# A change to a kernel

A Trainium2 kernel in raw Bass. Each change is traced through the code before it is run; then its result is given, and at the end why.

## The inputs

From the reference program:

~~~python
D_MODEL = 1024
BATCH = 1
SEQ = 1024
DEPTH = 2
DEC_BATCH = 8
DEC_SEQ = 16
PAST_LEN = 512
CHUNK = 64
Q_BLOCK = 128
HEAD_DIM = 64
N_HEADS = D_MODEL // 128
BR_W = N_HEADS * HEAD_DIM
H_A = N_HEADS
HD_A = HEAD_DIM
FORGET_BIAS = 3.0
H_B = N_HEADS
KV_B = max(1, N_HEADS // 4)
G_B = H_B // KV_B
HD_B = HEAD_DIM
WINDOW_B = 128
H_C = N_HEADS
NOPE_C = HEAD_DIM
ROPE_C = HEAD_DIM // 2
VHD_C = HEAD_DIM
Q_RANK = (3 * D_MODEL) // 8
KV_RANK = D_MODEL // 4
ROPE_THETA = 10000.0
LN_EPS = 1e-5
RMS_EPS = 1e-6
ALPHA = (2 * DEPTH) ** 0.25
BETA = (8 * DEPTH) ** -0.25
IN_SIZES = (BR_W, BR_W, BR_W, H_A, BR_W,
            H_B * HD_B, KV_B * HD_B, KV_B * HD_B, BR_W,
            Q_RANK, KV_RANK, ROPE_C, H_C * VHD_C,
            3 * D_MODEL)
IN_OFFSETS = tuple(int(o) for o in np.cumsum(IN_SIZES)[:-1])
N_IN = int(sum(IN_SIZES))
F32 = jnp.float32
kernel_name = 'hybrid_fox_swa_mla_streaming_step'
_drawn_inputs = setup_inputs
def setup_inputs(seed: int = 0) -> dict:
    key = jax.random.key(seed)
    ks = jax.random.split(key, 23)
    nrm = lambda k, shape, s: jax.random.normal(k, shape, F32) * s
    wb = min(WINDOW_B, PAST_LEN)
    return {
        'x_prompt': nrm(ks[0], (BATCH, SEQ, D_MODEL), 1.0),
        'x_sample': nrm(ks[1], (DEC_BATCH, DEC_SEQ, D_MODEL), 1.0),
        'cache_a_k': nrm(ks[2], (DEPTH, DEC_BATCH, PAST_LEN, H_A, HD_A), 1.0),
        'cache_a_v': nrm(ks[3], (DEPTH, DEC_BATCH, PAST_LEN, H_A, HD_A), 1.0),
        'cache_a_logf': jax.nn.log_sigmoid(FORGET_BIAS + nrm(ks[4], (DEPTH, DEC_BATCH, PAST_LEN, H_A), 1.0)),
        'cache_b_k': nrm(ks[5], (DEPTH, DEC_BATCH, wb, KV_B, HD_B), 1.0),
        'cache_b_v': nrm(ks[6], (DEPTH, DEC_BATCH, wb, KV_B, HD_B), 1.0),
        'cache_c_kv': nrm(ks[7], (DEPTH, DEC_BATCH, PAST_LEN, KV_RANK), 1.0),
        'cache_c_pe': nrm(ks[8], (DEPTH, DEC_BATCH, PAST_LEN, ROPE_C), 1.0),
        'ln_in_g': 1.0 + nrm(ks[9], (D_MODEL,), 0.02),
        'ln_in_b': nrm(ks[10], (D_MODEL,), 0.02),
        'w_in': nrm(ks[11], (DEPTH, D_MODEL, N_IN), D_MODEL ** -0.5),
        'b_f': FORGET_BIAS + nrm(ks[12], (DEPTH, H_A), 0.1),
        'w_uq': nrm(ks[13], (DEPTH, Q_RANK, H_C, NOPE_C + ROPE_C), Q_RANK ** -0.5),
        'w_uk': nrm(ks[14], (DEPTH, KV_RANK, H_C, NOPE_C), KV_RANK ** -0.5),
        'w_uv': nrm(ks[15], (DEPTH, KV_RANK, H_C, VHD_C), KV_RANK ** -0.5),
        'q_norm_g': 1.0 + nrm(ks[16], (DEPTH, Q_RANK), 0.02),
        'kv_norm_g': 1.0 + nrm(ks[17], (DEPTH, KV_RANK), 0.02),
        'sinks': nrm(ks[18], (DEPTH, H_B), 0.5),
        'w_br': nrm(ks[19], (DEPTH, 3, BR_W, D_MODEL), BETA * BR_W ** -0.5),
        'w_o': nrm(ks[20], (DEPTH, D_MODEL, D_MODEL), BETA * D_MODEL ** -0.5),
        'ln_g': 1.0 + nrm(ks[21], (DEPTH, D_MODEL), 0.02),
        'ln_b': nrm(ks[22], (DEPTH, D_MODEL), 0.02),
    }
def setup_inputs(seed=0):
    import zlib
    import numpy as np
    out = dict(_drawn_inputs(seed))
    spreads = {}
    factors = {'cache_a_k': 5.262,
     'cache_a_v': 4.029,
     'cache_a_logf': 8.0,
     'cache_c_kv': 8.0,
     'cache_c_pe': 8.0,
     'ln_in_g': 2.835,
     'ln_in_b': 2.719,
     'w_uq': 7.647,
     'w_uk': 8.0,
     'w_uv': 6.214,
     'q_norm_g': 8.0,
     'kv_norm_g': 2.956,
     'sinks': 29.176}
    for name, (base, spread) in spreads.items():
        noise = np.random.default_rng([zlib.crc32(name.encode()), seed]).standard_normal(out[name].shape)
        drawn = base * np.exp(spread * noise) if base else spread * noise
        out[name] = jnp.asarray(drawn.astype(out[name].dtype))
    for name, factor in factors.items():
        out[name] = (out[name] * factor).astype(out[name].dtype)
    return out
~~~

## The kernel

This version passes the check below. Parts that the changes do not touch are left out, as marked.

~~~python
from contextlib import ExitStack
import numpy as np
import concourse.bass as bass
from concourse import mybir
F32 = mybir.dt.float32
F32R = mybir.dt.float32r
BF16 = mybir.dt.bfloat16
ALU = mybir.AluOpType
ACT = mybir.ActivationFunctionType
AXX = mybir.AxisListType.X
ds = bass.ds
P = 128
D = 1024
DEPTH = 2
SEQ = 1024
NB, TS, PAST = 8, 16, 512
NT = SEQ // P + 1
PT = SEQ // P
TOK = NT * P
H, HD = 8, 64
# ... lines 21 to 23 left out
RP = 32
QR, KR = 384, 256
DC = HD + RP
ALPHA = float((2 * DEPTH) ** 0.25)
SCALE_C = float(DC ** -0.5)
LN_EPS, RMS_EPS = 1e-5, 1e-6
NEG = -1e30
FAR = -float(2 ** 100)
KT = D // P
# ... lines 33 to 47 left out
    of = lambda tiles, tokens: np.array([(tile == a) & tokens for a in tiles])
    stack = [np.ones((3, SEQ)),
             np.concatenate([of(range(PT), ~late), of(range(PT), late)]),
             FAR * np.concatenate([of(range(PT), late), of(range(-1, PT - 1), ~late)]),
             of(range(PT), ~late), FAR * of(range(PT), late)]
# ... lines 53 to 68 left out
class Chain:
    def __init__(self, eng, sem, base=0):
        self.eng, self.sem, self.base, self.n = eng, sem, base, 0
    def link(self, ins):
        ins.then_inc(self.sem, 1)
# ... lines 74 to 87 stand in the diff
        return [self.sem(f"{name}{i}") for i in range(n)]
    def end(self):
        self.nc.clear_and_free_semaphores(self.sems)
        self.nc.all_engine_barrier()
# ... lines 92 to 193 stand in the diff
    nc.vector.bn_aggr(mv[:, 0:2], st[:].rearrange("p a b -> p (a b)")).then_inc(var_ready, 1)
    dve.wait_ge(std_ready, t + 1)
# ... lines 196 to 198 left out
    nc.vector.tensor_tensor(x, x, gb[:, 1, :], ALU.add).then_inc(normed, 1)
GW = 256
EARLY_FILLS = 4
CHUNKS = [
# ... lines 203 to 208 left out
NCH = len(CHUNKS)
WIDTH = [sum(w for _, w in parts) for _, parts in CHUNKS]
SPANS = [slice(0, 512), slice(512, 1024), slice(PT * P, TOK)]
# ... lines 212 to 218 left out
STEPS = [(c, t) for c in range(NCH) for t in range(TILES[c])]
# ... lines 220 to 226 stand in the diff
    wh = ph.sb("wh", [P, 2, KT, 512], F32R)
    wl = ph.sb("wl", [P, 2, KT, 512], F32R)
# ... lines 229 to 231 left out
    tmp = ph.sb("tmp", [P, 512])
    ss = ph.sb("ss", [P, 4])
# ... lines 234 to 239 stand in the diff
    rope = flat[:, 0:NT * 128].rearrange("p (t c) -> p t c", t=NT)
# ... lines 241 to 243 left out
    x_loaded, x_taken = ph.ring("x_loaded", XA), ph.sem("x_taken")
# ... lines 245 to 247 left out
    wh_made, w_ready = ph.sem("wh_made"), ph.ring("w_ready", 2)
# ... lines 249 to 254 left out
    chain, achain = ph.sem("chain"), ph.sem("achain")
# ... lines 256 to 259 left out
        at = STEPS.index((c, t))
# ... lines 261 to 270 left out
        at = STEPS.index((c, t))
# ... lines 272 to 279 left out
        at = STEPS.index((c, t))
# ... lines 281 to 285 left out
        at = 0
        for col, w in CHUNKS[c][1]:
            eng.dma_start(raw[q][:, :, at:at + w], w_src[l, :, 2 * q:2 * q + 2, ds(col, w)]).then_inc(raw_loaded[q], 16)
            at += w
# ... lines 290 to 302 stand in the diff
                    return
                tile_turned(sp, i)
                h = HALF_OF[kind, t // 4]
# ... lines 306 to 322 stand in the diff
                        evacuated(sp, c, t)
                    for a, b, to in stores(c, t):
                        at = STEPS.index((c, t)) % 3
                        sp.dma_start(to(T, S, l, t), out[:, at, a:b]).then_inc(out_stored[at], 16)
                    if t % 2 == 1 and t < KT and c + 2 < NCH:
                        load_ahead(c + 2, t // 2)
            for j in range(3):
# ... lines 330 to 335 stand in the diff
                return (NCH - 2) + sum(len(parts) for _, parts in CHUNKS[NCH - 2:c + 1]) - came
            return c + 1 - came
# ... lines 338 to 343 stand in the diff
            nc.vector.tensor_tensor(wl[:, u, kt, 0:w], raw[kt // 2][:, kt % 2, 0:w],
                                    wh[:, u, kt, 0:w].bitcast(F32), ALU.subtract).then_inc(w_ready[u], 1)
        def take_turned(eng, copy, i, made):
# ... lines 347 to 351 left out
            copy(turned[:, h % 2, 0:blocks, (t % 4) * P:(t % 4 + 1) * P],
                 acc[:, 6 + i % 2, 0:blocks * P].rearrange("p (b n) -> p b n", b=blocks)).then_inc(made, 1)
        @block.gpsimd
        def _(pool):
            pool.wait_ge(x_taken, 2 * NT)
            for half in range(2):
                hi, lo = (C["gw0"][:, r, 4 * half:4 * half + 4] for r in range(2))
                pool.wait_ge(gw_loaded, 16 * (half + 1))
                nc.gpsimd.tensor_copy(hi, graw[half]).then_inc(gw_hi, 1)
                pool.wait_ge(gw_hi, half + 1)
                nc.gpsimd.tensor_tensor(lo, graw[half], hi.bitcast(F32), ALU.subtract).then_inc(gw_lo, 1)
            pool.wait_ge(gw_lo, 2)
# ... lines 364 to 370 stand in the diff
                    if n >= 4:
                        pe.wait_ge(xl_made, n - 3)
                    for j in range(4):
                        kt = 4 * g + j
                        mm = nc.tensor.transpose(acc[:, 4 + n % 4, j * P:(j + 1) * P],
                                                 xrow[:, t % XA, kt * P:(kt + 1) * P], C["ident"][:])
                    mm.then_inc(x_taken, 1)
# ... lines 378 to 388 left out
            def tile(c, t):
                u, w = c % 2, WIDTH[c]
                if t >= 3:
                    evacuated(pe, c, t - 3)
# ... lines 393 to 398 stand in the diff
                        bank = acc[:, 3 * u + t % 3, 0:n.stop - n.start]
                        hi, lo = (m[:, u, kt, b * P:(b + 1) * P] for m in (wh, wl))
                        mh, ml = (m[:, kt, n] for m in (xh, xl))
                    else:
                        bank = acc[:, 3 * u + t % 3, 0:w]
                        hi, lo = (m[:, kt, t * P:(t + 1) * P] for m in (xh, xl))
                        mh, ml = (m[:, u, kt, 0:w] for m in (wh, wl))
                    nc.tensor.matmul(bank, hi, mh, start=kt == 0, stop=False)
# ... lines 407 to 413 stand in the diff
                if c == 0:
                    pe.wait_ge(xl_made, 2 * (t + 1))
                elif t == 0:
                    pe.wait_ge(w_ready[c % 2], KT * (c // 2 + 1))
# ... lines 418 to 424 stand in the diff
                        turn(t + XA)
        @block.scalar
        def _(act):
            def x_high(t):
                for g in range(2):
                    n = 2 * t + g
                    act.wait_ge(x_taken, n + 1)
                    nc.scalar.activation(xh[:, 4 * g:4 * g + 4, t * P:(t + 1) * P],
                                         acc[:, 4 + n % 4, :].rearrange("p (j n) -> p j n", j=4),
# ... lines 434 to 452 stand in the diff
                    n = SPANS[TURNED_ROUND[t][1]]
                    n = n.stop - n.start
                    nc.scalar.activation(out[:, j, 0:n], bank[:, 0:n], ACT.Copy, scale=HD ** -0.5).then_inc(out_ready[u], 1)
# ... lines 456 to 459 left out
                elif kind in ("cq_bk", "bv_ckv"):
                    lat = bank[:, 0:QR] if kind == "cq_bk" else bank[:, 128:128 + KR]
# ... lines 462 to 466 left out
                    nc.scalar.activation(ss[:, j:j + 1], ss[:, j:j + 1], ACT.Sqrt, scale=1.0 / n,
                                         bias=C["eps"][:, 1:2]).then_inc(ss_ready, 1)
                i = turn_before(c, t)
# ... lines 470 to 478 stand in the diff
            def x_low(t):
                for g in range(2):
                    n = 2 * t + g
                    dve.wait_ge(xh_made, n + 1)
# ... lines 483 to 498 stand in the diff
                    nc.vector.tensor_tensor(o, bank, sig[:, j, :], ALU.mult).then_inc(out_ready[u], 1)
                elif kind == "bq":
# ... lines 501 to 504 left out
                    nc.vector.tensor_scalar(o, sig[:, j, :], HD ** -0.5, None, ALU.mult).then_inc(out_ready[u], 1)
# ... lines 506 to 513 left out
                elif kind == "bv_ckv":
# ... lines 515 to 522 left out
                    rotate(nc, ch, tmp, heads_of(o[:, 384:416], 1), heads_of(bank[:, 384:416], 1), ropec[:, t, :])\
                        .then_inc(out_ready[u], 1)
# ... lines 525 to 534 stand in the diff
def rotate(nc, ch, tmp, out, x, table):
    _, heads, width = x.shape
    half = width // 2
# ... lines 538 to 578 left out
    at = h if kind == "a" or x == "q" else h // G
# ... lines 580 to 589 left out
# ... lines 590 to 596 stand in the diff
# ... lines 597 to 603 left out
    RS, ON = 3, 4
# ... lines 605 to 610 left out
    tmp = ph.sb("tmp", [P, H * RP])
# ... lines 612 to 615 left out
    wq_loaded, wkv_loaded, rope_loaded, chain = (ph.sem(n) for n in ("wq_loaded", "wkv_loaded", "rope_loaded", "chain"))
# ... lines 617 to 621 left out
    made, act_out, dve_out = ph.sem("made"), ph.sem("act_out"), ph.sem("dve_out")
# ... lines 623 to 625 left out
    first_loaded = ph.sem("first_loaded")
# ... lines 627 to 667 left out
            def store(step):
                i = item_of(step)
                kind, *of = step
                item_out(sp, i)
                tile, w = out[:, i % ON, :], 512
                if kind == "v":
                    to = S["vc"][rows(of[0])]
                else:
                    b, g = of
                    w = SPANS[g].stop - SPANS[g].start
                    to = S[f"{kind[0]}cnT"][rows(b), SPANS[g]]
                sp.dma_start(to, tile[:, 0:w]).then_inc(out_stored[i % ON], 16)
# ... lines 680 to 726 left out
            def turn(t):
                u = t % RS
                pe.wait_ge(rows_loaded[u], 48 * (t // RS + 1) if t < PT else 48 * (t // RS) + 16)
                if t >= 1:
                    pe.wait_ge(ql_made, t)
                    pe.wait_ge(kl_made, t)
                for k in range(KQ):
                    mm = nc.tensor.transpose(tq[:, k * P:(k + 1) * P], ql[:, u, k * P:(k + 1) * P], C["ident"][:])
                if t < PT:
                    for k in range(KK):
                        nc.tensor.transpose(tk[:, k * P:(k + 1) * P], kl[:, u, k * P:(k + 1) * P], C["ident"][:])
                    mm = nc.tensor.transpose(tk[0:RP, KK * P:(KK + 1) * P], kp[:, u, :], C["ident"][:])
                mm.then_inc(t_made, 1)
# ... lines 740 to 748 left out
                nc.tensor.matmul(sums, C["tri"][:], z[:, 0:PT, :], start=True, stop=False)
                for t in range(PT - 1):
                    n = PT - 1 - t
                    mm = nc.tensor.matmul(sums[:, t + 1:PT, :], C["ones"][:], z[:, t:t + 1, :].to_broadcast([P, n, H]),
                                          start=False, stop=t == PT - 2)
# ... lines 754 to 794 left out
                    mm = nc.tensor.transpose(tp[:, b * P:(b + 1) * P], qpr[:, t % 2, b * P:(b + 1) * P], C["ident"][:])
# ... lines 796 to 931 left out
def attention_order():
# ... lines 933 to 955 left out
# ... lines 956 to 962 stand in the diff
# ... lines 963 to 969 left out
    xh, xl = C["xh"], C["xl"]
    graw, gout = ph.sb("graw", [P, KT // 2, GW]), ph.sb("gout", [P, GOUTS, GW])
    gw1 = ph.sb("gw1", [P, 2, KT, GW], F32R)
    raw_loaded, raw_free = ph.ring("raw_loaded", RAWS), ph.sem("raw_free")
    early_loaded = ph.sem("early_loaded")
    split_hi, split_low, split_done = ph.sem("split_hi"), ph.sem("split_low"), ph.sem("split_done")
# ... lines 976 to 982 left out
    chain = ph.sem("chain")
# ... lines 984 to 1029 left out
    LOW, UP = slice(0, HD), slice(HD, P)
    with nc.Block() as block:
# ... lines 1032 to 1055 left out
                sp.dma_start(tile[first:first + w, :, cols].bitcast(F32), S["stack"][at:at + w, :, cols])\
# ... lines 1057 to 1212 left out
                    mm = nc.tensor.matmul(ss[:, s, w - P:w], C["ident16"][:], C["mask_a"][:], start=False, stop=True,
                                          skip_group_check=True)
                mm.then_inc(s_made, 1)
            def turn(n, m):
                kind, at = UNITS[n][0], aside(n, m)
                pe.wait_ge(exp_ready, sub(n, m) + 1)
                for g, js in zip(groups["turn", n, m], copied_groups(kind, m // 2)):
                    bank_free(pe, g)
                    for j in js:
                        mm = nc.tensor.transpose(tr[:, g % 2, (j % 4) * P:(j % 4 + 1) * P], p[:, m % 2, at + j * P:at + (j + 1) * P],
                                                 C["ident"][:])
                    mm.then_inc(tr_made, 1)
# ... lines 1225 to 1245 left out
                nc.tensor.transpose(gate_at(n, a), sgr[:], C["ident"][:]).then_inc(sg_turned, 1)
# ... lines 1247 to 1275 left out
            def turn(n, m):
                if len(groups["turn", n, m]) == 2:
                    g = groups["turn", n, m][0]
                    act.wait_ge(tr_made, g + 1)
                    nc.scalar.activation(pt[:, m % 2, 0:512], tr[:, g % 2, :], ACT.Copy).then_inc(tr_taken[g % 2], 1)
# ... lines 1281 to 1306 left out
        def _(dve):
# ... lines 1308 to 1320 left out
                g, js = groups["turn", n, m][-1], copied_groups(kind, a)[-1]
# ... lines 1322 to 1347 left out
            for i, (x, u, half) in enumerate(AT_ONCE):
                of, hi, lo = halves(0, x, u, half)
                dve.wait_ge(first_hi, i + 1)
                to, part = (hi, UP) if x == "k" else (lo, LOW)
                nc.vector.tensor_tensor(to[part], of[part], hi[part].bitcast(F32), ALU.subtract).then_inc(first_lo, 1)
# ... lines 1353 to 1359 left out
    ph.end()
# ... lines 1361 to 1367 stand in the diff
    kb, vb = ph.sb("kb", [P, NB, P]), ph.sb("vb", [P, NB, P])
# ... lines 1369 to 1394 left out
        ph.sem(n) for n in ("const_f", "const_c", "sel_loaded", "gate_ab", "gate_c", "sink_loaded"))
# ... lines 1396 to 1398 left out
        ph.sem(n) for n in ("zeroed", "lf_ready", "sel_ready", "lfo_ready", "sink_set"))
# ... lines 1400 to 1406 left out
    chain, end_made, res_ready, stored, early_loaded = (
        ph.sem(n) for n in ("chain", "end_made", "res_ready", "stored", "early_loaded"))
    own = slice(PT * P, TOK)
    ident = C["ident"][:]
# ... lines 1411 to 1419 left out
    with nc.Block() as block:
# ... lines 1421 to 1483 left out
        def _(pool):
            nc.gpsimd.memset(qxa[:], 0.0).then_inc(zeroed, 1)
            nc.gpsimd.memset(qxb[:], 0.0).then_inc(zeroed, 1)
            nc.gpsimd.memset(win[:, 0:3 * P], 0.0).then_inc(zeroed, 1)
            nc.gpsimd.memset(win[:, 4 * P:], 1.0).then_inc(zeroed, 1)
            nc.gpsimd.tensor_copy(win[:, 3 * P:4 * P], C["tri"][:]).then_inc(zeroed, 1)
            pool.wait_ge(const_f, 16 * (KB + 2))
            nc.gpsimd.tensor_copy(lf[:, :, 1], lf[:, :, 0]).then_inc(lf_ready, 1)
            pool.wait_ge(sel_loaded, 32)
            nc.gpsimd.tensor_copy(selr[:], sel[:]).then_inc(sel_ready, 1)
        @block.tensor
        def _(pe):
            def turn(bank, tile, n):
                for j in range(n):
                    mm = nc.tensor.transpose(bank[:, j * P:(j + 1) * P], tile[:, j * P:(j + 1) * P], ident)
                return mm
# ... lines 1500 to 1514 left out
                nc.tensor.matmul(ssa[:, NK:NK + P], lf[:, k].rearrange("p r b h -> p (r b h)"), C["ones"][:],
                                 start=k == 0, stop=False)
# ... lines 1517 to 1550 left out
                nc.tensor.matmul(ssa[:, NK:NK + TS], C["ident16"][:], C["mask_o"][:], start=False, stop=True,
                                 skip_group_check=True).then_inc(sa_made, 1)
# ... lines 1553 to 1724 left out
        def _(dve):
            ch = Chain(dve, chain)
            dve.wait_ge(const_f, 16 * (KB + 2))
            for r in range(2):
                ins = nc.vector.tensor_tensor(
# ... lines 1730 to 1816 left out
EARLIEST, EARLY, EARLY_O = 3, 6, 5
FIRST_Q = 3
def load_first_rows(eng, C, T, t, loaded):
    eng.dma_start(C["early"][:, t, :], T["y_prompt"][0][rows(t)]).then_inc(loaded, 16)
def load_first_weights(eng, C, T, l, loaded):
    src = T["w_in"].rearrange("l (kt p) n -> l p kt n", p=P)[l, :, 0:2 * FIRST_Q, ds(CHUNKS[0][1][0][0], 512)]
    eng.dma_start(C["early2"][:].rearrange("p k (h n) -> p (k h) n", h=2), src).then_inc(loaded, 16)
# ... lines 1824 to 1827 left out
# ... lines 1828 to 1834 stand in the diff
    raw = ph.sb("raw", [P, 3, D])
# ... lines 1836 to 1840 left out
    tmp = ph.sb("tmp", [P, 512])
# ... lines 1842 to 1848 left out
    up_made, up_taken, chain = ph.sem("up_made"), ph.sem("up_taken"), ph.sem("chain")
    stored = ph.ring("stored", 2)
    w_src = w_br_tiles(T, l)
    AHEAD = ((0, 1), (2,))
# ... lines 1853 to 1856 left out
    with nc.Block() as block:
# ... lines 1858 to 1894 left out
            def turn(branches):
                pe.wait_ge(brt_loaded[PT % 2], 16 * (PT // 2) + 48)
                for g in branches:
                    if g == 2:
                        pe.wait_ge(bl_made, 3 * PT + 1)
                    for j in range(4):
                        mm = nc.tensor.transpose(tr[:, g % 2, j * P:(j + 1) * P], brt[:, PT % 2, 4 * g + j, :],
                                                 C["ident"][:])
                    mm.then_inc(tr_made, 1)
# ... lines 1904 to 1948 left out
        def _(dve):
# ... lines 1950 to 1961 left out
            for t in range(NT):
# ... lines 1963 to 1966 left out
                for n in range(3):
                    for half in range(2):
# ... lines 1969 to 1979 left out
                        ch.link(nc.vector.scalar_tensor_tensor(out=tmp[:], in0=gates[:, u, n, cols], scalar=1.0,
                                                               in1=acc[:, a, :], op0=ALU.add, op1=ALU.mult))
# ... lines 1982 to 1988 stand in the diff
    mix = ph.sb("mix", [P, 2, D])
    mh = ph.sb("mh", [P, 2, KT, P], F32R)
    ml = ph.sb("ml", [P, 2, KT, P], F32R)
    x = ph.sb("x", [P, 3, D])
    gb = ph.sb("gb", [P, 2, D])
    st = ph.sb("st", [P, 2, 6])
    mv = ph.sb("mv", [P, 2, 4])
    tr = ph.ps("tr", [P, 2, 512])
    acc = ph.ps("acc", [P, 4, 512])
    gb_loaded, raw_loaded = ph.sem("gb_loaded"), ph.sem("raw_loaded")
    wh_made, wl_made = ph.sem("wh_made"), ph.sem("wl_made")
    mix_loaded = ph.ring("mix_loaded", 2)
    x_loaded, x_stored = ph.ring("x_loaded", 3), ph.ring("x_stored", 3)
    tr_made, mh_made, ml_made = ph.sem("tr_made"), ph.sem("mh_made"), ph.sem("ml_made")
    y_made, y_taken, chain, first_loaded = (ph.sem(n) for n in ("y_made", "y_taken", "chain", "first_loaded"))
    var_ready, std_ready, normed = ph.sem("var_ready"), ph.sem("std_ready"), ph.sem("normed")
# ... lines 2005 to 2011 left out
    with nc.Block() as block:
        @block.sync
        def _(sp):
# ... lines 2015 to 2018 left out
            def load_x(t):
                if t >= 3:
                    sp.wait_ge(x_stored[t % 3], 16 * (t // 3))
                sp.dma_start(x[:, t % 3, :], x_rows(t)).then_inc(x_loaded[t % 3], 16)
# ... lines 2023 to 2026 left out
            sp.dma_start(gb[:, 0, :], T["ln_g"][ds(l, 1), :].to_broadcast([P, D])).then_inc(gb_loaded, 16)
            sp.dma_start(gb[:, 1, :], T["ln_b"][ds(l, 1), :].to_broadcast([P, D])).then_inc(gb_loaded, 16)
            for t in range(1, NT):
# ... lines 2030 to 2042 stand in the diff
                u = t % 2
                if t:
                    pe.wait_ge(mix_loaded[u], 16 * ((t + 1) // 2))
                for g in range(2):
                    n = 2 * t + g
                    if n >= 2:
                        pe.wait_ge(ml_made, n - 1)
                    for j in range(4):
                        k = 4 * g + j
                        mm = nc.tensor.transpose(tr[:, n % 2, j * P:(j + 1) * P], mix_tile(t)[:, k * P:(k + 1) * P],
                                                 C["ident"][:])
                    mm.then_inc(tr_made, 1)
# ... lines 2055 to 2080 left out
            def store(t):
                act.wait_ge(normed, t + 1)
                act.dma_start(x_rows(t), x[:, t % 3, :]).then_inc(x_stored[t % 3], 16)
# ... lines 2084 to 2144 left out
def build(nc, T):
    S = {name: nc.dram_tensor(f"scratch_{name}", (TOK, w), F32, kind="Internal").ap() for name, w in _SCRATCH}
    for name, channels in (("qaT", BR), ("kaT", BR), ("qbT", BR), ("kbT", KVB * HD),
                           ("qcnT", BR), ("qcpT", H * RP), ("kcnT", BR), ("kcpT", RP)):
        S[name] = nc.dram_tensor(f"scratch_{name}", (channels, TOK), F32, kind="Internal").ap()
    S["forget"] = nc.dram_tensor("scratch_forget", (3, H, SEQ), F32, kind="Internal").ap()
    S["stack"] = nc.dram_tensor("scratch_stack", (51, 2, SEQ), F32, kind="Internal").ap()
    S["brt"] = nc.dram_tensor("scratch_brt", (3 * BR, SEQ), F32, kind="Internal").ap()
    with ExitStack() as ctx:
        def keep(name, shape, dt=F32):
            return ctx.enter_context(nc.sbuf_tensor(f"keep_{name}", shape, dt))
        C = {"ident": keep("ident", [P, P]), "tri": keep("tri", [P, P]), "ident16": keep("ident16", [P, P], BF16),
             "mask_a": keep("mask_a", [P, P], BF16),
             "mask_o": keep("mask_o", [P, TS], BF16),
             "ones": keep("ones", [P, P]), "eps": keep("eps", [P, 2]),
# ... lines 2160 to 2170 stand in the diff
# ... lines 2171 to 2178 left out
    arrays, T = {}, {}
# ... lines 2180 to 2192 left out
        T[name] = nc.dram_tensor(f"in_{name}", a.shape, mybir.dt.from_np(a.dtype), kind="ExternalInput").ap()
    for name, shape in _OUTS:
        T[name] = nc.dram_tensor(f"out_{name}", shape, F32, kind="ExternalOutput").ap()
# ... lines 2196 to 2198 left out
~~~

## The check

Each version is built for the chip and then run in the instruction-level simulator with its race detector on. The run must end, and the outputs must be finite and agree with the reference within bounds. A version can fail by a data race, a semaphore race, a deadlock, NaN or inf, wrong values, a read of memory that it has not written, or a refusal by the build. The simulator fills memory that was never written with NaN and refuses most reads of bytes that still belong to an earlier tile. The race detector takes semaphore waits and drains, with what follows from them, as order. Queue order serves between TensorE's matmuls and transposes, except in the row-tile case below; on another engine it does not order a compute instruction's write after an earlier compute instruction's read, whatever the distance. It also counts as data races, when nothing orders them, two engines on one PSUM bank and 32-partition quadrant, reads included; two matmuls from different row tiles of one tiling mode into one bank and quadrant; and two Pool instructions in which different Q7 cores both read or both write the same 16 partitions, the cores being counted from each operand's start partition. A wait on an engine's compute instruction covers its earlier compute instructions. Most reads of SBUF or PSUM bytes last written under another tensor's name are refused, padding included.

## Change 1, to the kernel above

~~~diff
--- before.py
+++ after.py
@@ -74,14 +74,14 @@
         self.n += 1
         self.eng.wait_ge(self.sem, self.base + self.n)
 class Phase:
-    def __init__(self, nc, name):
-        self.nc, self.name, self.ctx, self.sems = nc, name, ExitStack(), []
+    def __init__(self, nc, name, l):
+        self.nc, self.name, self.l, self.ctx, self.sems = nc, name, l, ExitStack(), []
     def sb(self, name, shape, dt=F32):
-        return self.ctx.enter_context(self.nc.sbuf_tensor(f"{self.name}_{name}", shape, dt))
+        return self.ctx.enter_context(self.nc.sbuf_tensor(f"{self.name}_{name}{self.l}", shape, dt))
     def ps(self, name, shape):
-        return self.ctx.enter_context(self.nc.psum_tensor(f"{self.name}_{name}", shape, F32))
+        return self.ctx.enter_context(self.nc.psum_tensor(f"{self.name}_{name}{self.l}", shape, F32))
     def sem(self, name):
-        s = self.nc.alloc_semaphore(f"{self.name}_{name}")
+        s = self.nc.alloc_semaphore(f"{self.name}_{name}_{self.l}")
         self.sems.append(s)
         return s
     def ring(self, name, n):
@@ -92,102 +92,6 @@
         self.ctx.close()
 def rows(t):
     return slice(t * P, (t + 1) * P)
-def load_constants(nc, C, T, S):
-    ph = Phase(nc, "const")
-    loaded = ph.sem("loaded")
-    made = ph.sem("made")
-    masks = ph.sb("masks", [P, P + TS])
-    with nc.Block() as block:
-        @block.sync
-        def _(sp):
-            for to, of in ((C["ident"][:], T["c_ident"]), (C["tri"][:], T["c_tri"]),
-                           (masks[:, 0:P], T["c_mask_a"]), (masks[:, P:], T["c_mask_o"]),
-                           (S["stack"], T["c_stack"])):
-                sp.dma_start(to, of).then_inc(loaded, 16)
-            sp.wait_ge(loaded, 16 * 5)
-        @block.vector
-        def _(dve):
-            nc.vector.memset(C["ones"][:], 1.0).then_inc(made, 1)
-            nc.vector.memset(C["eps"][:, 0:1], LN_EPS).then_inc(made, 1)
-            nc.vector.memset(C["eps"][:, 1:2], RMS_EPS).then_inc(made, 1)
-            dve.wait_ge(loaded, 16 * 5)
-            nc.vector.tensor_copy(C["ident16"][:], C["ident"][:]).then_inc(made, 1)
-            nc.vector.tensor_copy(C["mask_a"][:], masks[:, 0:P]).then_inc(made, 1)
-            nc.vector.tensor_copy(C["mask_o"][:], masks[:, P:]).then_inc(made, 1)
-            dve.wait_ge(made, 6)
-    ph.end()
-def input_norm(nc, C, T):
-    ph = Phase(nc, "norm")
-    N = 4
-    x = ph.sb("x", [P, N, D])
-    gb = ph.sb("gb", [P, 2, D])
-    st = ph.sb("st", [P, 2, 6])
-    mv = ph.sb("mv", [P, 2, 5])
-    gb_loaded, chain, first_loaded = ph.sem("gb_loaded"), ph.sem("chain"), ph.sem("first_loaded")
-    x_loaded, x_stored = ph.ring("x_loaded", N), ph.ring("x_stored", N)
-    var_ready, std_ready, scale_ready = ph.sem("var_ready"), ph.sem("std_ready"), ph.sem("scale_ready")
-    centred, scaled, normed = ph.sem("centred"), ph.sem("scaled"), ph.sem("normed")
-    xin, xout = T["x_prompt"][0], T["y_prompt"][0]
-    xs, ys = (T[n].rearrange("b t d -> (b t) d") for n in ("x_sample", "y_sample"))
-    with nc.Block() as block:
-        @block.sync
-        def _(sp):
-            for t in range(NT):
-                if t >= N:
-                    sp.wait_ge(x_stored[t % N], 16 * (t // N))
-                sp.dma_start(x[:, t % N, :], xin[rows(t)] if t < PT else xs).then_inc(x_loaded[t % N], 16)
-            load_first_weights(sp, C, T, 0, first_loaded)
-            for t in range(EARLIEST):
-                load_first_rows(sp, C, T, t, first_loaded)
-            sp.wait_ge(first_loaded, 16 * (1 + EARLIEST))
-        @block.scalar
-        def _(act):
-            def store(t):
-                act.wait_ge(normed, t + 1)
-                act.dma_start(xout[rows(t)] if t < PT else ys, x[:, t % N, :]).then_inc(x_stored[t % N], 16)
-            act.dma_start(gb[:, 0, :], T["ln_in_g"].unsqueeze(0).to_broadcast([P, D])).then_inc(gb_loaded, 16)
-            act.dma_start(gb[:, 1, :], T["ln_in_b"].unsqueeze(0).to_broadcast([P, D])).then_inc(gb_loaded, 16)
-            for t in range(NT):
-                act.wait_ge(var_ready, t + 1)
-                nc.scalar.activation(mv[:, t % 2, 2:3], mv[:, t % 2, 1:2], ACT.Sqrt,
-                                     bias=C["eps"][:, 0:1]).then_inc(std_ready, 1)
-                act.wait_ge(scale_ready, t + 1)
-                nc.scalar.activation(x[:, t % N, :], x[:, t % N, :], ACT.Identity, scale=mv[:, t % 2, 3:4],
-                                     bias=mv[:, t % 2, 4:5]).then_inc(centred, 1)
-                if t >= 2:
-                    store(t - 2)
-            store(NT - 2)
-            store(NT - 1)
-            for s in range(N):
-                act.wait_ge(x_stored[s], 16 * ((NT + N - 1 - s) // N))
-        @block.vector
-        def _(dve):
-            ch = Chain(dve, chain)
-            def by_gain(t):
-                dve.wait_ge(centred, t + 1)
-                nc.vector.tensor_tensor(x[:, t % N, :], x[:, t % N, :], gb[:, 0, :], ALU.mult).then_inc(scaled, 1)
-            for t in range(NT):
-                dve.wait_ge(x_loaded[t % N], 16 * (t // N + 1))
-                m = mv[:, t % 2, :]
-                ch.link(nc.vector.bn_stats(st[:, 0, :], x[:, t % N, 0:512]))
-                ch.link(nc.vector.bn_stats(st[:, 1, :], x[:, t % N, 512:1024]))
-                nc.vector.bn_aggr(m[:, 0:2], st[:].rearrange("p a b -> p (a b)")).then_inc(var_ready, 1)
-                if t == 0:
-                    dve.wait_ge(gb_loaded, 32)
-                else:
-                    by_gain(t - 1)
-                dve.wait_ge(std_ready, t + 1)
-                ch.link(nc.vector.reciprocal(m[:, 3:4], m[:, 2:3]))
-                nc.vector.scalar_tensor_tensor(out=m[:, 4:5], in0=m[:, 0:1], scalar=-1.0, in1=m[:, 3:4],
-                                               op0=ALU.mult, op1=ALU.mult).then_inc(scale_ready, 1)
-            by_gain(NT - 1)
-        @block.gpsimd
-        def _(pool):
-            pool.wait_ge(gb_loaded, 32)
-            for t in range(NT):
-                pool.wait_ge(scaled, t + 1)
-                nc.gpsimd.tensor_tensor(x[:, t % N, :], x[:, t % N, :], gb[:, 1, :], ALU.add).then_inc(normed, 1)
-    ph.end()
 def norm_rows(nc, dve, ch, x, gb, st, mv, var_ready, std_ready, t, normed):
     ch.link(nc.vector.bn_stats(st[:, 0, :], x[:, 0:512]))
     ch.link(nc.vector.bn_stats(st[:, 1, :], x[:, 512:1024]))
@@ -220,7 +124,7 @@
 def tiles_before(c, parity=None):
     return sum(n for k, n in enumerate(TILES[:c]) if parity is None or k % 2 == parity)
 def projections(nc, C, T, S, l):
-    ph = Phase(nc, "proj")
+    ph = Phase(nc, "proj", l)
     xh, xl = C["xh"], C["xl"]
     raw_last = ph.sb("raw_last", [P, 2, 512])
     raw = [C["early2"][:, q, :].rearrange("p (h n) -> p h n", h=2) for q in range(FIRST_Q)] + [raw_last]
@@ -234,6 +138,21 @@
     gq = ph.sb("gq", [P, QR])
     gkv = ph.sb("gkv", [P, KR])
     turned = ph.sb("turned", [P, 2, 4, 512])
+    opening = l == 0
+    gain, offset = (turned[:, 0, 2 * r:2 * r + 2, :].rearrange("p b n -> p (b n)") for r in range(2))
+    st, mv = ph.sb("st", [P, 2, 6]), ph.sb("mv", [P, 2, 5])
+    const_loaded, ident_loaded, const_made = ph.sem("const_loaded"), ph.sem("ident_loaded"), ph.sem("const_made")
+    first_weights, gb_loaded, x_stored = ph.sem("first_weights"), ph.sem("gb_loaded"), ph.ring("x_stored", EARLIEST)
+    var_ready, std_ready, scale_ready, centred, normed = (
+        ph.sem(n) for n in ("var_ready", "std_ready", "scale_ready", "centred", "normed"))
+    AHEAD = {2: (0,), 3: (1,), 4: (2, 3), 5: (4, 5), 6: (6,), 7: (7,)}
+    def weights_after(c, t):
+        if c + 1 == NCH:
+            return ()
+        return AHEAD.get(t, ()) if opening and c == 0 else (t,) if t < KT else ()
+    def rows_of(at, t):
+        prompt, sample = at
+        return T[prompt][0][rows(t)] if t < PT else T[sample].rearrange("b t d -> (b t) d")
     XA = EARLIEST
     xrow = C["early"]
     flat = C["early"][:].rearrange("p k n -> p (k n)")
@@ -290,13 +209,27 @@
     with nc.Block() as block:
         @block.sync
         def _(sp):
-            for t in range(XA, NT):
-                sp.wait_ge(x_taken, 2 * (t - XA + 1))
-                src = T["y_prompt"][0][rows(t)] if t < PT else T["y_sample"].rearrange("b t d -> (b t) d")
-                sp.dma_start(xrow[:, t % XA, :], src).then_inc(x_loaded[t % XA], 16)
             def load_ahead(c, q):
                 sp.wait_ge(w_ready[(c - 1) % 2], KT * ((c - 1) // 2) + 2 * q + 2)
                 load(sp, c, q)
+            def load_x(t, of):
+                sp.dma_start(xrow[:, t % XA, :], rows_of(of, t)).then_inc(x_loaded[t % XA], 16)
+            def store_x(t):
+                sp.wait_ge(normed, t + 1)
+                sp.dma_start(rows_of(("y_prompt", "y_sample"), t), xrow[:, t % XA, :]).then_inc(x_stored[t % XA], 16)
+            if opening:
+                load_x(0, ("x_prompt", "x_sample"))
+                sp.dma_start(C["ident"][:], T["c_ident"]).then_inc(ident_loaded, 16)
+                load_first_weights(sp, C, T, l, first_weights)
+                for t in range(1, XA):
+                    load_x(t, ("x_prompt", "x_sample"))
+                for to, of in ((C["tri"][:], T["c_tri"]), (tmp[:, 0:P], T["c_mask_a"]), (tmp[:, P:P + TS], T["c_mask_o"]),
+                               (S["stack"], T["c_stack"])):
+                    sp.dma_start(to, of).then_inc(const_loaded, 16)
+            else:
+                for t in range(XA, NT):
+                    sp.wait_ge(x_taken, 2 * (t - XA + 1))
+                    load_x(t, ("y_prompt", "y_sample"))
             def store_turned(i):
                 kind, t, _, _ = TURNS[i]
                 if t % 4 < 3 and t < PT:
@@ -306,17 +239,29 @@
                 to = S[{"ak": "kaT", "bq": "qbT", "cq_bk": "kbT"}[kind]].rearrange("(b p) t -> p b t", p=P)
                 cols, n = (slice(512 * (t // 4), 512 * (t // 4) + 512), 512) if t < PT else (slice(PT * P, TOK), P)
                 sp.dma_start(to[:, :, cols], turned[:, h % 2, 0:to.shape[1], 0:n]).then_inc(turned_stored[h % 2], 16)
-            for q in range(4):
-                load_ahead(1, q)
+            if not opening:
+                for q in range(4):
+                    load_ahead(1, q)
             for c in range(NCH):
                 if c in (1, 2):
                     half = c - 1
+                    if opening:
+                        for t in range(half, XA, 2):
+                            sp.wait_ge(x_stored[t], 16 * (NT // XA))
                     sp.dma_start(graw[half], w_src[l, :, 4 * half:4 * half + 4, O_GATE:O_GATE + GW]).then_inc(gw_loaded, 16)
                 if c == 3:
                     sp.wait_ge(gw_lo, 2)
                     sp.dma_start(rope, T["c_rope_b"].rearrange("(t p) c -> p t c", p=P)).then_inc(tabs, 16)
                     sp.dma_start(ropec, T["c_rope_c"].rearrange("(t p) c -> p t c", p=P)).then_inc(tabs, 16)
                 for t in range(TILES[c]):
+                    if opening and c == 0:
+                        store_x(t)
+                        if t + XA < NT:
+                            sp.wait_ge(x_taken, 2 * (t + 1))
+                            sp.wait_ge(x_stored[t % XA], 16 * (t // XA + 1))
+                            load_x(t + XA, ("x_prompt", "x_sample"))
+                        if t < 4:
+                            load_ahead(1, t)
                     if turn_before(c, t) is not None:
                         store_turned(turn_before(c, t))
                     if stores(c, t):
@@ -330,6 +275,10 @@
                 sp.wait_ge(out_stored[j], 16 * sum(len(stores(*STEPS[i])) for i in range(j, len(STEPS), 3)))
             for h in range(2):
                 sp.wait_ge(turned_stored[h], 16 * len(HALVES[h::2]))
+            if opening:
+                for t in range(XA):
+                    sp.wait_ge(x_stored[t], 16 * (NT // XA))
+                sp.wait_ge(const_loaded, 16 * 4)
         def raw_loads(c, q):
             came = int(q < FIRST_Q)
             if c >= NCH - 2:
@@ -338,6 +287,8 @@
         def split_hi(act, c, u, kt, w=512):
             if raw_loads(c, kt // 2):
                 act.wait_ge(raw_loaded[kt // 2], 16 * raw_loads(c, kt // 2))
+            elif opening:
+                act.wait_ge(first_weights, 16)
             nc.scalar.activation(wh[:, u, kt, 0:w], raw[kt // 2][:, kt % 2, 0:w], ACT.Copy).then_inc(wh_made, 1)
         def split_lo(dve, c, u, kt, w=512):
             dve.wait_ge(wh_made, KT * c + kt + 1)
@@ -364,7 +315,9 @@
         @block.tensor
         def _(pe):
             def turn(t):
-                if t >= XA:
+                if opening:
+                    pe.wait_ge(normed, t + 1)
+                elif t >= XA:
                     pe.wait_ge(x_loaded[t % XA], 16 * (t // XA))
                 for g in range(2):
                     n = 2 * t + g
@@ -393,6 +346,8 @@
                 for kt in range(KT):
                     if c == 0 and t == 0:
                         pe.wait_ge(w_ready[0], kt + 1)
+                    if opening and c == 0 and kt == KT // 2 and t + 1 < NT:
+                        turn(t + 1)
                     if CHUNKS[c][0] == "aq":
                         b, n = TURNED_ROUND[t]
                         n = SPANS[n]
@@ -407,7 +362,9 @@
                     nc.tensor.matmul(bank, hi, ml, start=False, stop=False)
                     mm = nc.tensor.matmul(bank, lo, mh, start=False, stop=kt == KT - 1)
                 mm.then_inc(acc_ready, 1)
-            for t in range(2):
+            if opening:
+                pe.wait_ge(ident_loaded, 16)
+            for t in range(1 if opening else 2):
                 turn(t)
             pe.wait_ge(xl_made, 2)
             for c, t in STEPS:
@@ -418,7 +375,7 @@
                 tile(c, t)
                 if turn_before(c, t) is not None:
                     turn_out(turn_before(c, t))
-                if c == 0:
+                if c == 0 and not opening:
                     if t == 0:
                         turn(2)
                     if t + XA < NT:
@@ -434,19 +391,45 @@
                                          ACT.Copy).then_inc(xh_made, 1)
             def copy(to, of):
                 return nc.scalar.activation(to, of, ACT.Copy)
+            def root(t):
+                act.wait_ge(var_ready, t + 1)
+                nc.scalar.activation(mv[:, t % 2, 2:3], mv[:, t % 2, 1:2], ACT.Sqrt,
+                                     bias=C["eps"][:, 0:1]).then_inc(std_ready, 1)
+            def scale(t):
+                act.wait_ge(scale_ready, t + 1)
+                nc.scalar.activation(xrow[:, t % XA, :], xrow[:, t % XA, :], ACT.Identity, scale=mv[:, t % 2, 3:4],
+                                     bias=mv[:, t % 2, 4:5]).then_inc(centred, 1)
+            if opening:
+                act.dma_start(gain, T["ln_in_g"].unsqueeze(0).to_broadcast([P, D])).then_inc(gb_loaded, 16)
+                act.dma_start(offset, T["ln_in_b"].unsqueeze(0).to_broadcast([P, D])).then_inc(gb_loaded, 16)
             for q in range(FIRST_Q, 4):
                 load(act, 0, q)
             act.dma_start(gq[:], T["q_norm_g"][ds(l, 1), :].to_broadcast([P, QR])).then_inc(tabs, 16)
             act.dma_start(gkv[:], T["kv_norm_g"][ds(l, 1), :].to_broadcast([P, KR])).then_inc(tabs, 16)
-            x_high(0)
-            for kt in range(KT):
-                split_hi(act, 0, 0, kt)
-            for t in range(1, XA):
-                x_high(t)
+            if opening:
+                act.wait_ge(const_made, 3)
+                root(0)
+                scale(0)
+                root(1)
+                split_hi(act, 0, 0, 0)
+                scale(1)
+                x_high(0)
+                for kt in range(1, KT):
+                    split_hi(act, 0, 0, kt)
+                root(2)
+                scale(2)
+            else:
+                x_high(0)
+                for kt in range(KT):
+                    split_hi(act, 0, 0, kt)
+                for t in range(1, XA):
+                    x_high(t)
             n_ss = 0
             for at, (c, t) in enumerate(STEPS):
                 kind, u, j = CHUNKS[c][0], c % 2, at % 3
                 bank = acc[:, 3 * u + t % 3, :]
+                if opening and c == 0 and t + 1 < NT:
+                    x_high(t + 1)
                 act.wait_ge(acc_ready, at + 1)
                 slot_free(act, c, t)
                 if kind == "aq":
@@ -470,9 +453,13 @@
                 if i is not None and TURNS[i][0] != "ak":
                     take_turned(act, copy, i, q_turned)
                 if c == 0 and t + XA < NT:
-                    x_high(t + XA)
-                if t < KT and c + 1 < NCH:
-                    split_hi(act, c + 1, 1 - u, t, WIDTH[c + 1])
+                    if opening:
+                        root(t + XA)
+                        scale(t + XA)
+                    else:
+                        x_high(t + XA)
+                for kt in weights_after(c, t):
+                    split_hi(act, c + 1, 1 - u, kt, WIDTH[c + 1])
         @block.vector
         def _(dve):
             ch = Chain(dve, chain)
@@ -483,16 +470,63 @@
                     dst = (slice(None), slice(4 * g, 4 * g + 4), slice(t * P, (t + 1) * P))
                     nc.vector.tensor_tensor(xl[dst], acc[:, 4 + n % 4, :].rearrange("p (j n) -> p j n", j=4),
                                             xh[dst].bitcast(F32), ALU.subtract).then_inc(xl_made, 1)
-            x_low(0)
-            for kt in range(KT):
-                split_lo(dve, 0, 0, kt)
-            for t in range(1, XA):
-                x_low(t)
+            def stats(t):
+                dve.wait_ge(x_loaded[t % XA], 16 * (t // XA + 1))
+                ch.link(nc.vector.bn_stats(st[:, 0, :], xrow[:, t % XA, 0:512]))
+                ch.link(nc.vector.bn_stats(st[:, 1, :], xrow[:, t % XA, 512:1024]))
+                nc.vector.bn_aggr(mv[:, t % 2, 0:2], st[:].rearrange("p a b -> p (a b)")).then_inc(var_ready, 1)
+            def centre(t):
+                m = mv[:, t % 2, :]
+                dve.wait_ge(std_ready, t + 1)
+                ch.link(nc.vector.reciprocal(m[:, 3:4], m[:, 2:3]))
+                nc.vector.scalar_tensor_tensor(out=m[:, 4:5], in0=m[:, 0:1], scalar=-1.0, in1=m[:, 3:4],
+                                               op0=ALU.mult, op1=ALU.mult).then_inc(scale_ready, 1)
+            def finish(t):
+                x = xrow[:, t % XA, :]
+                dve.wait_ge(centred, t + 1)
+                ch.link(nc.vector.tensor_tensor(x, x, gain, ALU.mult))
+                nc.vector.tensor_tensor(x, x, offset, ALU.add).then_inc(normed, 1)
+            if opening:
+                nc.vector.memset(C["ones"][:], 1.0).then_inc(const_made, 1)
+                nc.vector.memset(C["eps"][:, 0:1], LN_EPS).then_inc(const_made, 1)
+                nc.vector.memset(C["eps"][:, 1:2], RMS_EPS).then_inc(const_made, 1)
+                stats(0)
+                centre(0)
+                stats(1)
+                dve.wait_ge(gb_loaded, 32)
+                finish(0)
+                centre(1)
+                split_lo(dve, 0, 0, 0)
+                x_low(0)
+                for kt in range(1, KT):
+                    split_lo(dve, 0, 0, kt)
+                finish(1)
+                stats(2)
+                centre(2)
+            else:
+                x_low(0)
+                for kt in range(KT):
+                    split_lo(dve, 0, 0, kt)
+                for t in range(1, XA):
+                    x_low(t)
             n_sig = n_ss = 0
             for at, (c, t) in enumerate(STEPS):
                 kind, u, j = CHUNKS[c][0], c % 2, at % 3
                 bank = acc[:, 3 * u + t % 3, :]
                 o = out[:, j, :]
+                if opening and c == 0:
+                    if t + 1 < NT:
+                        x_low(t + 1)
+                    if t + 2 < NT:
+                        finish(t + 2)
+                    if t + XA < NT:
+                        stats(t + XA)
+                        centre(t + XA)
+                    if t == NT - 1:
+                        dve.wait_ge(const_loaded, 16 * 4)
+                        nc.vector.tensor_copy(C["ident16"][:], C["ident"][:])
+                        nc.vector.tensor_copy(C["mask_a"][:], tmp[:, 0:P])
+                        ch.link(nc.vector.tensor_copy(C["mask_o"][:], tmp[:, P:P + TS]))
                 if kind.startswith("silu"):
                     n_sig += 1
                     dve.wait_ge(sig_ready, n_sig)
@@ -525,10 +559,10 @@
                 i = turn_before(c, t)
                 if i is not None and TURNS[i][0] == "ak":
                     take_turned(dve, nc.vector.tensor_copy, i, k_turned)
-                if c == 0 and t + XA < NT:
+                if c == 0 and t + XA < NT and not opening:
                     x_low(t + XA)
-                if t < KT and c + 1 < NCH:
-                    split_lo(dve, c + 1, 1 - u, t, WIDTH[c + 1])
+                for kt in weights_after(c, t):
+                    split_lo(dve, c + 1, 1 - u, kt, WIDTH[c + 1])
     ph.end()
 def heads_of(ap, heads):
     return ap.rearrange("p (h d) -> p h d", h=heads)
@@ -590,7 +624,7 @@
 ITEMS = [step for step in LAT_STEPS if step[0] in ("qn", "kn", "v")]
 BY_DVE = {"kn"}
 def latent_keys(nc, C, T, S, l):
-    ph = Phase(nc, "lat")
+    ph = Phase(nc, "lat", l)
     KQ, KK = QR // P, KR // P
     g_made, g_taken, g_stored = ph.sem("g_made"), ph.sem("g_taken"), ph.sem("g_stored")
     wq = C["early"][:, :, 0:H * DC].rearrange("p k (h e) -> p k h e", h=H)
@@ -956,7 +990,7 @@
     assert not fills
     return order
 def prompt_attention(nc, C, T, S, l):
-    ph = Phase(nc, "att")
+    ph = Phase(nc, "att", l)
     order = attention_order()
     kx, ky = ph.sb("kx", [P, 2, 2, SEQ], F32R), ph.sb("ky", [P, 2, 2, SEQ], F32R)
     qx, qy = ph.sb("qx", [P, 2, SEQ], F32R), ph.sb("qy", [P, 2, SEQ], F32R)
@@ -1361,7 +1395,7 @@
 def groups_all(groups):
     return [g for gs in groups.values() for g in gs]
 def stream_attention(nc, C, T, S, l):
-    ph = Phase(nc, "str")
+    ph = Phase(nc, "str", l)
     U, UC, KB, NK = 2, 3, PAST // P, PAST
     ka, va = ph.sb("ka", [P, U, 4, NK]), ph.sb("va", [P, U, KB, BR])
     kc, pct = ph.sb("kc", [P, UC, KB, KR]), ph.sb("pct", [RP, UC, NK])
@@ -1828,7 +1862,7 @@
 def w_o_tiles(T, l):
     return T["w_o"].rearrange("l (k p) d -> l p k d", p=P)[l]
 def up_projection(nc, C, T, S, l):
-    ph = Phase(nc, "up")
+    ph = Phase(nc, "up", l)
     KB = 3 * BR // P
     wh = ph.sb("wh", [P, KB, D], F32R)
     wl = ph.sb("wl", [P, KB, D], F32R)
@@ -1982,7 +2016,7 @@
                         nc.vector.tensor_tensor(mix[:, u, cols], mix[:, u, cols], tmp[:], ALU.add).then_inc(up_taken, 1)
     ph.end()
 def output_projection(nc, C, T, S, l):
-    ph = Phase(nc, "out")
+    ph = Phase(nc, "out", l)
     wh = ph.sb("wh", [P, KT, D], F32R)
     wl = ph.sb("wl", [P, KT, D], F32R)
     raw = ph.sb("raw", [P, KT - EARLY_O, D])
@@ -2030,13 +2064,14 @@
                 if t + 1 < NT:
                     load_mix(t + 1)
                 load_x(t)
-                if t == EARLIEST + 2:
+                if t == EARLIEST + 2 and l + 1 < DEPTH:
                     sp.wait_ge(wl_made, EARLY_O)
                     sp.wait_ge(tr_made, 2)
-                    load_first_weights(sp, C, T, DEPTH - 1, first_loaded)
+                    load_first_weights(sp, C, T, l + 1, first_loaded)
                     for of in range(EARLIEST):
                         load_first_rows(sp, C, T, of, first_loaded)
-            sp.wait_ge(first_loaded, 16 * (1 + EARLIEST))
+            if l + 1 < DEPTH:
+                sp.wait_ge(first_loaded, 16 * (1 + EARLIEST))
         @block.tensor
         def _(pe):
             def turn(t):
@@ -2160,11 +2195,9 @@
              "forget": keep("forget", [P, NT, H]), "fsum": keep("fsum", [P, PT, H])}
         C["early"] = keep("early", [P, EARLIEST, D])
         C["early2"] = keep("early2", [P, EARLY - EARLIEST, D])
-        load_constants(nc, C, T, S)
-        input_norm(nc, C, T)
-        with nc.Fori(0, DEPTH) as l:
-            with nc.sbuf_tensor("keep_xh", [P, KT, TOK], F32R) as xh, nc.sbuf_tensor("keep_xl", [P, KT, TOK], F32R) as xl, \
-                    nc.sbuf_tensor("keep_gw0", [P, 2, KT, GW], F32R) as gw0:
+        for l in range(DEPTH):
+            with nc.sbuf_tensor(f"keep_xh{l}", [P, KT, TOK], F32R) as xh, nc.sbuf_tensor(f"keep_xl{l}", [P, KT, TOK], F32R) as xl, \
+                    nc.sbuf_tensor(f"keep_gw{l}", [P, 2, KT, GW], F32R) as gw0:
                 C["xh"], C["xl"], C["gw0"] = xh, xl, gw0
                 projections(nc, C, T, S, l)
                 latent_keys(nc, C, T, S, l)
~~~

### Trace

**Step 1, the hunks.**
- `Phase` takes `l`; SBUF, PSUM and semaphore names gain the layer number.
- `load_constants` and `input_norm` are removed.
- `projections` gains `opening`, `gain`/`offset` (views of `turned[:, 0]`), `st`, `mv`, ten new semaphore names (`x_stored` a ring of three), `AHEAD`, `weights_after` and `rows_of`.
- Sync: `load_x`, `store_x`, constant loads into `tmp`, `ident`, `tri` and `stack`; opening-only row loads, stores and `load_ahead(1, t)`; waits at `c` 1 and 2 and at the end.
- `split_hi` waits `first_weights`.
- PE: `turn` waits `normed`; `turn(t + 1)` moves inside tile t at `kt == KT // 2`.
- Scalar: `root`, `scale`, `x_high(t + 1)` before `acc_ready`; splits follow `weights_after`.
- Vector: `stats`, `centre`, `finish`, memsets, mask copies; splits follow `weights_after`.
- Other phases pass `l`; the output phase preloads for `l + 1` only; the build loop becomes a Python `range`.

**Step 2, names and indices.** Could two tensors share a name? `keep_gw{l}` gives `keep_gw0` and `keep_gw1`; the attention phase's own tensor becomes `att_gw10` and `att_gw11`. No clash shows. `ds(l, 1)` with an integer is an ordinary slice. In layer 1, `turn(t)` waits `x_loaded` at `16 * (t // XA)`, 16 for row 3, matching one load per slot after the preload.

**Step 3, the removed block's readers.** `C["eps"]` is now written by Vector memsets that increment `const_made`; Scalar does `act.wait_ge(const_made, 3)` before `root(0)`. `C["ident"]` comes under `ident_loaded`, and PE waits 16 before the first transpose. The first weights go to `early2` under `first_weights`. For chunk 0, `raw_loads(0, 0)` is 0 + 1 - 1 = 0, so `split_hi` takes the `elif` and waits 16. For q = 3 it is 1, and `load(act, 0, 3)` supplies it. All ordered.

**Step 4, `st` and `mv` reuse.** Can `stats(t + 1)` write `st` while `bn_aggr` of t still reads it? In the prologue `centre(0)` waits `std_ready` 1 before `stats(1)`; Scalar's `root(0)` waited `var_ready` 1, so the aggregate is finished. `centre(1)` precedes `stats(2)`, and later calls come in pairs. `mv` slot 0 is rewritten by `stats(2)` after `finish(0)` waited `centred` 1, which follows Scalar's reads of columns 2 to 4. Slot 1 is rewritten by `stats(3)` after `finish(1)` and `finish(2)`. This closes.

**Step 5, the prologue's waits, walked.**
- Vector: `stats(0)` gives `var_ready` 1. Scalar: `root(0)` gives `std_ready` 1. Vector: `centre(0)` gives `scale_ready` 1. Scalar: `scale(0)` gives `centred` 1.
- Vector: `stats(1)`, `gb_loaded` 32, `finish(0)` gives `normed` 1. Scalar's `root(1)` gives `std_ready` 2; `centre(1)` gives `scale_ready` 2.
- Scalar splits kt 0 and runs `scale(1)`. PE's `turn(0)` raises `x_taken` to 2, and `x_high(0)` and `x_low(0)` follow.
- The remaining chunk 0 splits bring `w_ready[0]` to 8. `finish(1)` gives `normed` 2; `stats(2)`, `root(2)`, `centre(2)` and `scale(2)` give `centred` 3.

Nothing is circular up to here. PE's `turn(1)` inside tile 0 needs `normed` 2, which does not depend on that tile.

**Step 6, row slots.** `load_x(t + XA)` comes after `x_taken` 2(t + 1) and `x_stored[t % XA]` at `16 * (t // XA + 1)`. At t = 0 these are 2 and 16, so the transposes and the store of row 0 have both finished reading before row 3 lands. The overwrite is ordered.

**Step 7, the Sync queue through chunk 0.** Does Sync still reach each row load in time?
- t = 0: `store_x(0)` (`normed` 1), load of row 3, then `load_ahead(1, 0)`, waiting `w_ready[0]` ≥ 2. Reached.
- t = 1: `store_x(1)` (`normed` 2), load of row 4, `load_ahead(1, 1)` with `w_ready[0]` ≥ 4. Reached. Any store of the tile waits on its evacuation, which can come in steps 0 and 1.
- The unchanged tail then runs: `if t % 2 == 1 and t < KT and c + 2 < NCH: load_ahead(c + 2, t // 2)`. `c == 3` is among the handled chunks, and `NCH` exceeds 2. The call is `load_ahead(2, 0)`, and `(c - 1) % 2` = 1 and `KT * ((c - 1) // 2) + 2 * q + 2` = 0 + 0 + 2. Sync waits `w_ready[1]` ≥ 2.

Who raises `w_ready[1]`? Only `split_lo` with u = 1, that is chunk 1. In the old schedule chunk 1's kt 0 and 1 were split at t = 0 and 1. Now `weights_after(0, t)` reads `AHEAD`: nothing at t = 0 and 1, kt 0 at t = 2, kt 1 at t = 3. So Sync at t = 1 waits for the end of Vector's step 3.

**Step 8, can Vector get there without Sync?** Vector step 0 runs `x_low(1)`, `finish(2)`, `stats(3)`; row 3 is loaded. Step 1 runs `x_low(2)`, `finish(3)`, `stats(4)`; row 4 was loaded by Sync earlier in t = 1. Step 2 runs `x_low(3)`, `finish(4)`, then `stats(5)`: `dve.wait_ge(x_loaded[t % XA], 16 * (t // XA + 1))` is `x_loaded[2]` ≥ 32. Row 2 gave 16. The other 16 come from `load_x(5, ...)`, which Sync issues at t = 2, behind the wait of step 7. Vector's `weights_after(0, 2)` split lies after `stats(5)` in its stream, so `w_ready[1]` stays at 0.

The cycle: Sync at t = 1 needs `w_ready[1]` = 2; Vector at step 2 needs row 5; row 5 needs Sync at t = 2. No other engine loads rows in the opening. Scalar stops too: `root(5)` needs `var_ready` 6. PE stops behind them.

**Step 9, is the wait really taken?** The tail has no `opening` guard and is indented in the same `for t` loop, after the store block. `w_ready` is a ring allocated fresh for this phase, so nothing left over can satisfy it. The values do not depend on timing.

**Step 10, remaining places.** `tmp` holds the masks and `turned[:, 0]` holds the gain rows during chunk 0; whether chunk 0's evacuation touches them lies in lines left out. Reloading `early` as `graw` would be ordered for row 8: the wait of `load_ahead(2, 3)` for `w_ready[1]` 8 follows `x_low(8)`. That code is not reached.

**Step 11, weighing.** Up to the stall the accesses traced are ordered by semaphores. The stall in steps 7 and 8 is certain on every schedule, in chunk 0 of layer 0. The hidden uses of `tmp` and `turned` are only possible faults. The forecast is a deadlock: Sync on `w_ready[1]`, Vector on `x_loaded[2]`.

Verdict before the run: it deadlocks (chance of passing: 3 in 100).

### Result

The version deadlocked.

~~~text
DeadlockException: Deadlock detected!
simulate(): machine quiescent with 22 timeline(s) still parked — deadlock:
  core 0 I-2776: parked on SemWait { wait: SyncWait { sync_type: semaphore, id: 108, ant_name: Some("proj_var_ready_0"), wait_mode: sem_ge_imm, wait_value: Some(6), wait_reg: None }, receive_overhead_ns: 8 }
  core 0 I-3379: parked on SemWait { wait: SyncWait { sync_type: semaphore, id: 118, ant_name: Some("proj_x_loaded2_0"), wait_mode: sem_ge_imm, wait_value: Some(32), wait_reg: None }, receive_overhead_ns: 7 }
[cut]
~~~

## Trying a fix

Steps 7 and 8 found this: Vector is parked on `proj_x_loaded2_0` at 32 and Scalar on `proj_var_ready_0` at 6; the Sync entry is cut. Chunk 2's `load_ahead` has to follow `AHEAD`, after the row load its step needs.

~~~diff
--- before.py
+++ after.py
@@ -270,5 +270,9 @@
                         at = STEPS.index((c, t)) % 3
                         sp.dma_start(to(T, S, l, t), out[:, at, a:b]).then_inc(out_stored[at], 16)
-                    if t % 2 == 1 and t < KT and c + 2 < NCH:
+                    if opening and c == 0:
+                        for kt in AHEAD.get(t, ()):
+                            if kt % 2 == 1:
+                                load_ahead(2, kt // 2)
+                    elif t % 2 == 1 and t < KT and c + 2 < NCH:
                         load_ahead(c + 2, t // 2)
             for j in range(3):
~~~

Quarters 0 to 3 of chunk 2 now load at t = 3, 4, 5 and 7, each waiting only for splits of that step, whose row t + 3 Sync has already loaded. The last wait still follows `x_low(8)`, which protects `early`, and the load counts are unchanged. The remaining risk is in code that the stall hid: the left-out uses of `tmp`, `turned` and `graw`, and later phases under the unrolled layers. Chance of passing: 77 in 100.

The patched version passed the check.

The run confirms that the patch cures the stall in the simulator; it was not run on a chip. It adds no needless order, but gives up the early slots of quarters 0 and 1. Moving kt 0 and 1 to `AHEAD` entries by t = 1, and kt 2 and 3 by t = 3, is another place, untried. "waiting only for splits of that step" is false: kt 0 and 6 come a step earlier; at t = 7 no row t + 3 exists. Protecting `early` assumed left-out `graw` lines.

## Why change 1 failed

The deciding rule is that a wait stops everything behind it on its queue. Before the change, chunk 1's kt 0 and 1 were split at t = 0 and 1, and all rows were loaded before the chunk loop, so no row stood behind a wait for a split. The Trainium skill's page on debugging hangs lists unsatisfiable waits as a cause, so a chip would hang too (not run).

The trace in hindsight. The trace's forecast was right, by the real cause; steps 7 and 8 decided it.

Step 1 is false in "ten new semaphore names": the diff adds eleven, counting the `x_stored` ring as one. Step 4 is false in "Scalar's reads of columns 2 to 4": Scalar reads columns 1, 3 and 4 of `mv` and writes column 2; the order it claims still holds. Step 7's "that is chunk 1" is too narrow, since chunk 3 also splits with u = 1, but later, so the stall stands.

Step 7's remark on the tile's stores rested on left-out `stores` lines, and step 10's "Reloading `early` as `graw`" on the left-out definition of `graw`. Step 10 also left open whether evacuation touches `tmp` or `turned` in chunk 0. The patched version keeps those uses and passes the check, which settles that doubt for the simulator only.

To carry over. When a change delays the instructions that raise a semaphore and moves other loads into the same in-order loop, recompute every unchanged wait on that semaphore in the loop, and check whether the delayed producer now needs a load queued behind that wait.
